# A change to a kernel

A Trainium2 kernel in raw Bass. Each change is traced through the code before it is run; then its result is given, and at the end why.

## The inputs

From the reference program:

~~~python
D_MODEL = 1024
BATCH = 1
SEQ = 512
DEPTH = 1
CTX_LEN = 256
GRID_W = 64
HEAD_DIM = 128
N_Q_HEADS = D_MODEL // HEAD_DIM
N_KV_HEADS = N_Q_HEADS // 4
GQA_GROUP = N_Q_HEADS // N_KV_HEADS
ROPE_AXIS_DIM = HEAD_DIM // 2
ROPE_THETA = 10000.0
Q_BLOCK = 128
CONV_DIM = D_MODEL
CONV_WIDTH = 31
PEER_HEADS = 8
PEER_N_KEYS = 128
PEER_EXPERTS = PEER_N_KEYS * PEER_N_KEYS
PEER_TOPK = 16
PEER_KEY_DIM = 256
PEER_HALF = PEER_KEY_DIM // 2
PEER_CHUNK = 128
N_MOD = 6
EPS = 1e-6
Q_W = N_Q_HEADS * HEAD_DIM
KV_W = N_KV_HEADS * HEAD_DIM
IN_SPLITS = (Q_W, Q_W + KV_W, Q_W + 2 * KV_W, Q_W + 2 * KV_W + 2 * CONV_DIM, Q_W + 2 * KV_W + 2 * CONV_DIM + D_MODEL)
IN_W = IN_SPLITS[-1] + D_MODEL
N_MIXERS = 4
HEAD_DIM_2 = 64
N_Q_HEADS_2 = D_MODEL // HEAD_DIM_2
N_KV_HEADS_2 = 4
GQA_GROUP_2 = N_Q_HEADS_2 // N_KV_HEADS_2
ATTN_Q_DIM = N_Q_HEADS_2 * HEAD_DIM_2
ATTN_KV_DIM = N_KV_HEADS_2 * HEAD_DIM_2
ATTN_IN_DIM = ATTN_Q_DIM + 2 * ATTN_KV_DIM
SWA_WINDOW = 128
def setup_inputs(seed=0):
    out = dict(first_inputs(seed))
    for name, value in second_inputs(seed + 1).items():
        if name != "x":
            out[name + "_2"] = value
    return out
def setup_inputs(seed=0):
    import zlib
    import numpy as np
    out = dict(_drawn_inputs(seed))
    spreads = {}
    factors = {'ctx': 4.949,
     'b_mod': 3.969,
     'norm1_g': 2.966,
     'q_norm_g': 8.0,
     'k_norm_g': 8.0,
     'conv_b': 8.0,
     'conv_ln_g': 3.062,
     'conv_ln_b': 8.0,
     'norm_mix_2': 5.83,
     'norm_ffn_2': 4.054,
     'swa_sinks_2': 30.808}
    for name, (base, spread) in spreads.items():
        noise = np.random.default_rng([zlib.crc32(name.encode()), seed]).standard_normal(out[name].shape)
        drawn = base * np.exp(spread * noise) if base else spread * noise
        out[name] = __import__('jax').numpy.asarray(drawn.astype(out[name].dtype))
    for name, factor in factors.items():
        out[name] = (out[name] * factor).astype(out[name].dtype)
    return out
~~~

## The kernel

This version passes the check below. Parts that the changes do not touch are left out, as marked.

~~~python
from contextlib import ExitStack
import concourse.bass as bass
from concourse import mybir
F32 = mybir.dt.float32
F32R = mybir.dt.float32r
BF16 = mybir.dt.bfloat16
U32 = mybir.dt.uint32
ACT = mybir.ActivationFunctionType
ALU = mybir.AluOpType
AX = mybir.AxisListType
P = 128
D = 1024
KT = D // P
T = 512
TT = T // P
CTX = 256
S1 = T + CTX
ST = S1 // P
NH, NKV = 8, 2
TAPS = 31
PAD = TAPS // 2
GW = T + 2 * PAD
# ... lines 23 to 25 left out
NK = 128
NH2, NKV2, HD2 = 16, 4, 64
FF = 2816
# ... lines 29 to 36 stand in the diff
AO = Q + NH
CO = AO + 2 * KT
WO = CO + 2 * KT
WQ = WO + KT
EU = WQ + HP
# ... lines 42 to 44 left out
GU = SO + KT
DN = GU + 2 * FT
PANELS = DN + FT
# ... lines 48 to 54 stand in the diff
_at = 0
for _name, _n in (("b_mod", MOD_N), ("norm1", KT), ("norm2", KT), ("final1", KT), ("conv_w", KT * TAPS),
                  ("conv_b", KT), ("ln_g", KT), ("ln_b", KT), ("q_g", 1), ("k_g", 1), ("mix", KT), ("ffn", KT),
                  ("final2", KT), ("c", 2 * KT), ("sinks", NH2), ("slopes", NH2), ("ident", P), ("ones", P),
                  ("perm", P), ("iota", P), ("zero", 1)):
    SMALL[_name] = (_at, _n)
    _at += _n
SMALL_N = _at
ARENA = 20736
A_G = 0
A_CONV = A_G + KT * GW
A_K = A_CONV + KT * T
A_V = A_K + NKV * S1
A_Q = A_V + ST * 2 * P
# ... lines 69 to 75 stand in the diff
A_ROT = A_QN + 2 * T
A_VF = A_ROT + 2 * T
# ... lines 78 to 83 stand in the diff
A_STAGE = (0, 8192)
A_V1 = 8192
A_I1 = A_V1 + 64 * TOPK
# ... lines 87 to 95 left out
assert A_KEYS + HP * P <= 16384 and A_BF + T // 2 <= ARENA
A_WR, A_GR, A_Z = 0, 4 * T, 8 * T
A_Q2 = 0
A_K2 = A_Q2 + 8 * T
# ... lines 100 to 106 stand in the diff
        def sb(name, shape, dt=F32):
            return ctx.enter_context(nc.sbuf_tensor(name, shape, dt))
        def sem(name):
            return ctx.enter_context(nc.semaphore(name))
        x = sb("x", [P, KT, T])
        raw = sb("raw", [P, RAW, D])
        whi = sb("whi", [P, SPLIT, D], F32R)
        wlo = sb("wlo", [P, SPLIT, D], F32R)
# ... lines 115 to 118 left out
        sm = sb("sm", [P, SMALL_N])
        mod = sb("mod", [P, MOD_N, 2])
        gs1 = sb("gs1", [P, KT])
        gs1c = sb("gs1c", [P, KT])
        gs2 = sb("gs2", [P, KT])
        c_act = sb("c_act", [P, KT, 2])
        iota_b = sb("iota_b", [P, P], BF16)
        tiny = sb("tiny", [P, 64])
        sq = sb("sq", [P, 2, T])
        rstd = sb("rstd", [P, T])
        nt = sb("nt", [P, 2, T])
        ar = sb("ar", [P, ARENA])
        ps = ctx.enter_context(nc.psum_tensor("ps", [P, 8, T], F32))
        def area(at, *dims):
            n = 1
            for d in dims:
                n *= d
            v = ar[:, at:at + n]
            if len(dims) == 2:
                v = v.rearrange("p (a b) -> p a b", a=dims[0])
            elif len(dims) == 3:
                v = v.rearrange("p (a b c) -> p a b c", a=dims[0], b=dims[1])
            return v
        def col(name, i=0, n=1):
            at = SMALL[name][0] + i
            return sm[:, at:at + n]
        ident, ones, perm = col("ident", 0, P), col("ones", 0, P), col("perm", 0, P)
        f32 = lambda ap: ap.bitcast(F32)
        landed = [sem(f"landed{i}") for i in range(RAW)]
        hi_ready = sem("hi_ready")
        lo_ready = sem("lo_ready")
        used = sem("used")
# ... lines 151 to 158 stand in the diff
        x_ready = sem("x_ready")
# ... lines 160 to 165 stand in the diff
        qs_ready, sc_ready, top_ready, mx_ready, p_ready, rs_ready, pn_ready, pt_ready, pt_done, pv_ready, ohi_ready, o_ready = (
            sem(n) for n in ("qs_ready", "sc_ready", "top_ready", "mx_ready", "p_ready", "rs_ready", "pn_ready", "pt_ready",
                             "pt_done", "pv_ready", "ohi_ready", "o_ready"))
        cv_sum, cv_mu, cv_xc, cv_sq, cv_used, cv_var, cv_rt, cv_rstd, cv_t, cv_act, cv_hi, cv_ready = (
            sem(n) for n in ("cv_sum", "cv_mu", "cv_xc", "cv_sq", "cv_used", "cv_var", "cv_rt", "cv_rstd", "cv_t",
                             "cv_act", "cv_hi", "cv_ready"))
        co_mul = sem("co_mul")
        mhi_ready, m_ready = sem("mhi_ready"), sem("m_ready")
        qk_ready, s_ready, s_done = sem("qk_ready"), sem("s_ready"), sem("s_done")
        lv1, lv2, soft, soft_d, soft_e, ijw_t, ijw = (sem(n) for n in ("lv1", "lv2", "soft", "soft_d", "soft_e", "ijw_t", "ijw"))
        hot_ready, w_ready, w_staged = (sem(n) for n in ("hot_ready", "w_ready", "w_staged"))
        w_out = [sem(f"w_out{i}") for i in range(2)]
        ge_out = [sem(f"ge_out{i}") for i in range(4)]
        wg_in = [sem(f"wg_in{i}") for i in range(4)]
        z_ready, zhi_ready, zlo_ready, y_done = (sem(n) for n in ("z_ready", "zhi_ready", "zlo_ready", "y_done"))
        v2_feat, v2_turned, v2_done = sem("v2_feat"), sem("v2_turned"), sem("v2_done")
        sc2, bias2, mx2, nmx2, e2, snk2, den2, rec2, pn2, pt2, ptc2, pv2, ohi2, o2 = (
            sem(n) for n in ("sc2", "bias2", "mx2", "nmx2", "e2", "snk2", "den2", "rec2", "pn2", "pt2", "ptc2",
                             "pv2", "ohi2", "o2"))
        act_done, dhi_ready, dlo_ready, y2_done, out_done = (
            sem(n) for n in ("act_done", "dhi_ready", "dlo_ready", "y2_done", "out_done"))
        g_pad = area(A_G, KT, GW)
        conv = area(A_CONV, KT, T)
        kT = area(A_K, NKV, S1)
        v_tok = area(A_V, ST, 2 * P)
        qT = area(A_Q, NH, T)
        v_feat = area(A_VF, NKV, S1)
        q_slot = nt
# ... lines 194 to 199 stand in the diff
        prob = area(A_P, 2, S1)
        probT = area(A_PT, 2, ST, P)
        merged = area(A_M, KT, T)
# ... lines 203 to 212 left out
        hot = [v[:, :, :].rearrange("p a b -> p (a b)").bitcast(BF16).rearrange("p (t k n) -> p t k n", t=4, k=4)
               for v in (sq, nt)]
        tok_w = [q_key[:, 0, :], q_key[:, 1, :], rstd[:, :]]
        w_bf = area(A_BF, T // 2).bitcast(BF16)
        q2 = area(A_Q2, 8, T)
        k2 = area(A_K2, 2, T)
# ... lines 219 to 232 stand in the diff
            sp.dma_start(sm[:, :], small).then_inc(small_in, 16)
            def load(g, u):
                sp.dma_start(raw[:, u, :], panels[g]).then_inc(landed[u], 16)
            def load_dyn(i, g0, u):
                sp.wait_ge(lo_ready, i * 4 + (g0 + u - RAW + 1 - U))
                send(i, g0, u)
# ... lines 239 to 283 stand in the diff
            sp.dma_start(keys, keys_d).then_inc(keys_in, 16)
            with sp.Fori(1, (EV - WQ) // 4) as i:
                for u in range(4):
                    load_dyn(i, WQ, u)
            def load_wg(i, u):
                sp.dma_start(w_ring[:, u, :], w_d[bass.ds(i * 4 + u, 1)].rearrange("a p n -> (a p) n")).then_inc(wg_in[u], 16)
                sp.dma_start(ge_ring[:, u, :], ge_d[bass.ds(i * 4 + u, 1)].rearrange("a p n -> (a p) n")).then_inc(wg_in[u], 16)
            for done in w_out:
                sp.wait_ge(done, 16 * 4)
            for u in range(4):
                sp.wait_ge(ge_out[u], 16)
# ... lines 295 to 297 left out
            for done in ge_out:
                sp.wait_ge(done, 16 * (NK // 4))
# ... lines 300 to 315 left out
        def _(pe):
            def panel(g, u, bank, hi, lo, free, ready=None):
# ... lines 318 to 327 left out
                last.then_inc(used, 1)
            def strips(first, count, hi, lo, after=None, ready=None):
# ... lines 330 to 337 left out
                if count > 4:
                    with pe.Fori(1, count // 4) as i:
                        four(i)
            def norm_stats(n, src_width=T):
                for k in range(KT):
# ... lines 343 to 363 stand in the diff
                w_l = wlo[:, wu % SPLIT, k * P:(k + 1) * P]
                pe.matmul(bank, w_h, hi, start=first, stop=False)
                pe.matmul(bank, w_h, lo, start=False, stop=False)
                return pe.matmul(bank, w_l, hi, start=False, stop=last)
            def head_stats(n, slot, width=T):
                pe.wait_ge(ksq, n + 1)
                if not isinstance(n, int) or n:
                    pe.wait_ge(krt, n)
                pe.matmul(ps[:, 4, 0:width], ones, sq[:, slot, 0:width], start=True, stop=True).then_inc(kstat, 1)
            def head_rot(m, slot, normed):
# ... lines 374 to 376 left out
                pe.matmul(ps[:, 5, :], perm, q_n[:, slot, :], start=True, stop=True).then_inc(krot, 1)
            def kv_panel(u):
                g = KV + u
                pe.wait_ge(lo_ready, g + (1 - U))
                pe.wait_ge(bank_free, r_of(g) + 1)
# ... lines 382 to 422 left out
            pe.wait_ge(bank_free, r_of(AO) + 4)
            def att_scores(i, s):
                hu, t = s // TT % 2, s % TT
                b = 2 * (t % 2)
                if t == 0:
                    pe.wait_ge(qs_ready, i * 2 + (s // TT + 1))
                pe.matmul(ps[:, b, :], q_slot[:, hu, t * P:(t + 1) * P], kT[:, hu, 0:T], start=True, stop=True)
                pe.matmul(ps[:, b + 1, 0:CTX], q_slot[:, hu, t * P:(t + 1) * P], kT[:, hu, T:S1], start=True,
                          stop=True).then_inc(sc_ready, 1)
# ... lines 432 to 444 stand in the diff
                last.then_inc(pt_ready, 1)
                if ahead:
                    att_scores(i, s + 2)
                pe.wait_ge(pt_done, n + 1)
                if t == 0:
                    pe.wait_ge(o_ready, i * 2 + (hu + 1))
# ... lines 451 to 458 left out
            with pe.Fori(1, NH // 2 - 1) as i:
                for s in range(2 * TT):
                    att_step(i, s)
            for s in range(2 * TT):
                att_step(NH // 2 - 1, s, s + 2 < 2 * TT)
            pe.wait_ge(o_ready, NH + 2)
            with pe.Fori(0, 2 * KT // 4) as i:
# ... lines 466 to 472 stand in the diff
            last.then_inc(cv_sum, 1)
            for k in range(KT):
                pe.wait_ge(cv_sq, k + 1)
                pe.matmul(ps[:, 5, :], ones, sq[:, k % 2, :], start=(k == 0), stop=(k == KT - 1)).then_inc(cv_used, 1)
            pe.wait_ge(cv_ready, KT)
            with pe.Fori(0, 2 * KT // 4) as i:
# ... lines 479 to 484 stand in the diff
            def key_scores(i, u):
                for v in ((u - 1,) if 0 < u < 4 else (3,) if u == 4 else ()):
                    pe.wait_ge(qk_ready, i * 4 + (v + 1))
                    if not isinstance(i, int) or i:
                        pe.wait_ge(s_done, i * 4 + (v - 3))
                    for t in range(TT):
                        last = pe.matmul(ps[:, 4 + v, t * P:(t + 1) * P], q_key[:, v % 2, t * P:(t + 1) * P],
                                         keys[:, bass.ds(i * 4 + v, 1), :], start=True, stop=True)
# ... lines 493 to 496 left out
            for a in range(3):
                src = ij[:, a, :] if a < 2 else best.rearrange("p a b -> p (a b)")
# ... lines 499 to 549 left out
            pe.wait_ge(bank_free, r_of(SO) + 4)
            pe.wait_ge(v2_done, 2)
            groups = [(b, kt, half) for b in range(TT) for kt in range(2) for half in range(2)]
            def swa_scores(n):
                b, kt, half = groups[n]
                rows_ = slice(half * HD2, (half + 1) * HD2)
                if n >= 2:
                    pe.wait_ge(bias2, 4 * (n - 1))
                for r in range(4):
                    dst = ps[:, 2 * (n % 2) + r // 2, (r % 2) * 256 + (P if b == 0 else 0):(r % 2) * 256 + 256]
                    last = pe.matmul(dst, q2[rows_, kt * 4 + r, b * P:(b + 1) * P],
                                     k2[rows_, kt, max(b - 1, 0) * P:(b + 1) * P], start=True, stop=True)
                last.then_inc(sc2, 1)
            def swa_turn(n):
                b, kt, half = groups[n]
                tiles = (1,) if b == 0 else (0, 1)
                pe.wait_ge(pn2, n + 1)
                if n:
# ... lines 568 to 574 stand in the diff
                tiles = (1,) if b == 0 else (0, 1)
                pe.wait_ge(ptc2, n + 1)
                if n >= 2:
                    pe.wait_ge(o2, n - 1)
                rows_ = slice(half * HD2, (half + 1) * HD2)
                kv = 2 * kt + half
                for s in tiles:
# ... lines 582 to 593 stand in the diff
            norm_stats(5)
            strips(GU, 2 * FT, a_hi, a_lo, ready=(h_ready, 4 * KT))
            pe.wait_ge(bank_free, r_of(DN) + 4)
# ... lines 597 to 607 left out
        def _(act):
            def hi(g, u, i=None):
                act.wait_ge(landed[u % RAW], (g // 4 + rounds(g)) * 16 if i is None else i)
# ... lines 611 to 806 left out
            norm_sq(4, x)
            norm_hi(3, a_hi, lambda k: col("zero"))
# ... lines 809 to 823 stand in the diff
                if b == 0:
                    act.activation(p2T[:, 1, :], ps[:, 5, :], ACT.Copy).then_inc(ptc2, 1)
                else:
                    act.activation(p2T[:, :, :], ps[:, 4:6, :], ACT.Copy).then_inc(ptc2, 1)
            def swa_hi(n):
                b, kt, half = groups[n]
# ... lines 830 to 870 left out
        def _(dve):
# ... lines 872 to 876 left out
            def done(i, first, u):
                dve.wait_ge(used, i * 4 + (first + u + 1))
            def step(i, first, u):
                lo_next(i, first, u)
                dve.wait_ge(used, i * 4 + (first + u + 1))
            def norm_rstd(n, r=rstd[:, :]):
                dve.wait_ge(rt_ready, n + 1)
                dve.reciprocal(r, r).then_inc(rstd_ready, 1)
                dve.wait_ge(rstd_ready, n + 1)
            def norm_apply(m, src, gain, shift, hi_, lo_, width=T, r=rstd[:, :]):
                def low(k):
                    dve.wait_ge(nhi_ready, m * KT + k + 1)
                    dve.scalar_tensor_tensor(lo_[:, k, 0:width], nt[:, k % 2, 0:width], shift(k), f32(hi_[:, k, 0:width]),
                                             ALU.add, ALU.subtract).then_inc(h_ready, 1)
                for k in range(KT):
# ... lines 892 to 895 left out
                        dve.wait_ge(h_ready, m * KT)
                    dve.scalar_tensor_tensor(nt[:, k % 2, 0:width], src[:, k, 0:width], gain(k), r,
# ... lines 898 to 909 stand in the diff
            dve.wait_ge(used, U)
# ... lines 911 to 943 stand in the diff
                dve.wait_ge(krstd, n + 1)
                dve.scalar_tensor_tensor(dst, src, gain, rstd[:, 0:width], ALU.mult, ALU.mult).then_inc(kn, 1)
                dve.wait_ge(kn, n + 1)
            def head_turn(m, slot, dst):
                dve.tensor_tensor(q_rot[:, 0, :], q_n[:, slot, :], cos, ALU.mult).then_inc(kcos, 1)
                dve.wait_ge(krot, m + 1)
                dve.tensor_tensor(q_rot[:, 1, :], ps[:, 5, :], sin, ALU.mult).then_inc(ksin, 1)
                dve.wait_ge(kcos, m + 1)
                dve.wait_ge(ksin, m + 1)
                dve.tensor_tensor(dst, q_rot[:, 0, :], q_rot[:, 1, :], ALU.add).then_inc(k_done, 1)
# ... lines 954 to 956 left out
            dve.sem_inc(bank_free, 1)
# ... lines 958 to 985 left out
            def att_max(i, s):
# ... lines 987 to 989 left out
                dve.tensor_reduce(tiny[:, 4 + t:5 + t], ps[:, 2 * (t % 2):2 * (t % 2) + 2, :].rearrange("p a b -> p (a b)")[:, 0:S1],
                                  AX.X, ALU.max).then_inc(top_ready, 1)
                dve.wait_ge(top_ready, n + 1)
                dve.tensor_scalar(tiny[:, t:t + 1], tiny[:, 4 + t:5 + t], -(P ** -0.5), None, ALU.mult).then_inc(mx_ready, 1)
            def att_lo(m, h, hu):
                dve.wait_ge(ohi_ready, m + 1)
                at = bass.ds(h, 1) if not isinstance(h, int) else slice(h, h + 1)
                dve.tensor_tensor(b_lo[:, at, :], ps[:, 6 + hu, :].unsqueeze(1), f32(b_hi[:, at, :]), ALU.subtract).then_inc(o_ready, 1)
            def att_step(i, s, ahead=True, more=True):
# ... lines 999 to 1001 left out
                dve.reciprocal(tiny[:, 12 + t:13 + t], tiny[:, 8 + t:9 + t]).then_inc(rs_ready, 1)
                dve.wait_ge(rs_ready, n + 1)
                dve.tensor_scalar(prob[:, t % 2, :], prob[:, t % 2, :], tiny[:, 12 + t:13 + t], None, ALU.mult).then_inc(pn_ready, 1)
                if t == 0 and hu == 0:
                    att_queries(i + NH // 2, 1)
                elif t == 0 and more:
# ... lines 1008 to 1013 stand in the diff
                    att_lo(i * 2 - 1, i + (NH // 2 - 1), 1)
            att_queries(0, 0)
            att_max(0, 0)
            att_max(0, 1)
            for s in range(2 * TT):
                att_step(0, s)
            with dve.Fori(1, NH // 2 - 1) as i:
                for s in range(2 * TT):
                    att_step(i, s)
# ... lines 1023 to 1041 stand in the diff
            for k in range(KT):
                dve.tensor_tensor(conv[:, k, :], conv[:, k, :], nt[:, 0, :], ALU.subtract).then_inc(cv_xc, 1)
            dve.wait_ge(cv_rt, 1)
            dve.reciprocal(rstd[:, :], rstd[:, :]).then_inc(cv_rstd, 1)
            dve.wait_ge(cv_rstd, 1)
            dve.wait_ge(cv_xc, KT)
            for k in range(KT + 1):
                if k < KT:
                    if k >= 2:
                        dve.wait_ge(cv_act, k - 1)
                    dve.tensor_tensor(nt[:, k % 2, :], conv[:, k, :], rstd[:, :], ALU.mult).then_inc(cv_t, 1)
                if k:
                    dve.wait_ge(cv_hi, k)
# ... lines 1055 to 1060 stand in the diff
                        dve.wait_ge(gate_ready, p + (2 * KT + 1))
                        dve.tensor_tensor(nt[:, u // 2, :], sq[:, u // 2, :], ps[:, u, :], ALU.mult).then_inc(co_mul, 1)
# ... lines 1063 to 1068 stand in the diff
            def add_to_x(first, count, gain, ready0, arrived):
                with dve.Fori(0, count // 4) as i:
                    for u in range(4):
                        arrived(i, first, u)
                        n = i * 4 + u
                        xn = x[:, bass.ds(n, 1), :]
                        if gain is None:
                            dve.tensor_tensor(xn, ps[:, u, :], xn, ALU.add).then_inc(x_ready, 1)
                        else:
                            dve.scalar_tensor_tensor(xn, ps[:, u, :], mod[:, bass.ds(n + gain, 1), 0], xn, ALU.mult, ALU.add).then_inc(x_ready, 1)
                        dve.wait_ge(x_ready, n + (ready0 + 1))
                        dve.sem_inc(bank_free, 1)
# ... lines 1081 to 1138 left out
            at = lambda c, o: A + c * words + o
# ... lines 1140 to 1201 left out
            def one_hot(n, v):
                for t in range(4):
                    at = bass.ds(n * 4 + t, 1) if not isinstance(n, int) else slice(n * 4 + t, n * 4 + t + 1)
# ... lines 1205 to 1215 left out
            def weigh(i, u):
                n = i * 4 + u
                slot, times = u % 4, u // 4
# ... lines 1219 to 1251 left out
            for u in range(2):
                dve.wait_ge(used, SW + u + 1)
                dve.tensor_copy(k2[:, u, :], ps[:, u, :]).then_inc(bank_free, 1)
            for u in range(2):
                dve.wait_ge(used, SW + u + 3)
                dve.tensor_copy(v2_feat_sb[:, u, :], ps[:, 2 + u, :]).then_inc(v2_feat, 1)
            dve.wait_ge(v2_feat, 2)
            dve.sem_inc(bank_free, 2)
# ... lines 1260 to 1262 left out
            with dve.Fori(0, 2) as i:
                for u in range(4):
                    step(i, SW + 4, u)
                    dve.tensor_scalar(q2[:, bass.ds(i * 4 + u, 1), :], ps[:, u, :], HD2 ** -0.5, None, ALU.mult).then_inc(bank_free, 1)
# ... lines 1267 to 1303 stand in the diff
                dve.wait_ge(ohi2, n + 1)
                at = slice(b * P, (b + 1) * P)
                dve.tensor_tensor(b_lo[rows_, kt * 4:kt * 4 + 4, at], ps[rows_, 6 + n % 2, :].rearrange("p (r t) -> p r t", r=4),
                                  f32(b_hi[rows_, kt * 4:kt * 4 + 4, at]), ALU.subtract).then_inc(o2, 1)
            dve.wait_ge(dist_in, 16)
            dve.wait_ge(bank_free, r_of(SO) + 4)
# ... lines 1310 to 1344 left out
            for k in range(KT):
                dve.tensor_tensor(x[:, k, :], ps[:, k, :], x[:, k, :], ALU.add).then_inc(y2_done, 1)
            norm_rstd(6)
            dve.wait_ge(y2_done, KT)
            for k in range(KT):
                dve.scalar_tensor_tensor(x[:, k, :], x[:, k, :], col("final2", k), rstd[:, :], ALU.mult, ALU.mult).then_inc(out_done, 1)
        @block.gpsimd
        def _(pool):
            nc.gpsimd.memset(g_pad[:, :, 0:PAD], 0.0)
            nc.gpsimd.memset(g_pad[:, :, PAD + T:GW], 0.0).then_inc(pad_ready, 1)
            pool.wait_ge(small_in, 16)
            def lo(g, u):
                pool.wait_ge(hi_ready, g + (1 - U))
                nc.gpsimd.tensor_tensor(wlo[:, u % SPLIT, :], raw[:, u % RAW, :], f32(whi[:, u % SPLIT, :]), ALU.subtract).then_inc(lo_ready, 1)
            with pool.Fori(0, (AO - U) // 4) as i:
                for u in range(4):
                    lo(i * 4 + (U + u), u)
            lo(AO, 0)
# ... lines 1363 to 1369 stand in the diff
                    nc.gpsimd.tensor_tensor(tmp, g_pad[:, n, j:j + T], col("conv_w", n * TAPS + j).to_broadcast([P, T]),
                                            ALU.mult).then_inc(pool_mul, 1)
                    pool.wait_ge(pool_mul, i * TAPS + j + 1)
                    nc.gpsimd.tensor_tensor(conv[:, n, :], tmp, conv[:, n, :] if j else col("conv_b", n).to_broadcast([P, T]),
                                            ALU.add).then_inc(pool_tap, 1)
            with pool.Fori(0, (EV - AO) // 4) as i:
                for u in range(4):
                    lo(i * 4 + (AO + 1 + u), u + 1)
def kernel(**inputs):
# ... lines 1379 to 1393 left out
    conv_a, conv_b = w_in[qkv:qkv + KT], w_in[qkv + KT:qkv + 2 * KT]
# ... lines 1395 to 1415 left out
    for d in range(P):
        first = d % half < quarter
        perm[d + quarter if first else d - quarter, d] = -1.0 if first else 1.0
    gap = (P + np.arange(P))[:, None] - np.arange(2 * P)[None, :]
    dist = np.where((gap >= 0) & (gap < P), gap, 1e30).astype(f)
    dist = np.stack([dist, np.full_like(dist, 1e30)], axis=1)
    slopes = -np.exp2(-8.0 * np.arange(1, NH2 + 1, dtype=f) / NH2).astype(f)
    wide = lambda v: np.broadcast_to(v, (P, v.shape[-1]))
    parts = {
        "b_mod": tiles(a["b_mod"][0]), "norm1": tiles(a["norm1_g"][0]), "norm2": tiles(a["norm2_g"][0]),
        "final1": tiles(a["final_norm_g"]), "conv_w": a["conv_dw"][0].T.reshape(KT, P, TAPS).transpose(1, 0, 2).reshape(P, -1),
        "conv_b": tiles(a["conv_b"][0]), "ln_g": tiles(a["conv_ln_g"][0]), "ln_b": tiles(a["conv_ln_b"][0]),
# ... lines 1428 to 1447 left out
~~~

## The check

Each version is built for the chip and then run in the instruction-level simulator with its race detector on. The run must end, and the outputs must be finite and agree with the reference within bounds. A version can fail by a data race, a semaphore race, a deadlock, NaN or inf, wrong values, a read of memory that it has not written, or a refusal by the build. The simulator fills memory that was never written with NaN and refuses most reads of bytes that still belong to an earlier tile.

## Change 1, to the kernel above

~~~diff
--- before.py
+++ after.py
@@ -29,8 +29,9 @@
 FT = FF // P
 EPS = 1e-6
 MOD_N = 6 * KT
+RAW_SLOTS = 4
 MOD1 = 2 * KT
-MOD_RING = KT
+MOD_RING = RAW_SLOTS
 U = MOD1
 KV = U + 2 * KT
 Q = KV + 4
@@ -48,7 +49,7 @@
 E_SOFT = 52
 E_TURN = 52
 E_W = 56
-RAW = 4
+RAW = RAW_SLOTS
 SPLIT = 2
 BANKS = 4
 SMALL = {}
@@ -69,7 +70,7 @@
 A_TMP = A_Q + NH * T
 A_X = A_TMP + T
 A_MOD = A_CONV
-A_XCTX = A_X
+A_XCTX = A_MOD + (MOD1 - MOD_RING) * D
 A_COS = A_X
 A_SIN = A_COS + T
 A_QN = A_SIN + T
@@ -78,6 +79,9 @@
 A_P = A_X
 A_PT = A_P + 2 * S1
 A_M = A_X
+A_MOD2 = A_K
+A_FOLD = A_MOD2 + RAW_SLOTS * D
+assert A_FOLD + 4 * P <= A_TMP
 A_XEND = A_X + 4608
 assert A_XEND <= ARENA
 A_S = 0
@@ -100,7 +104,7 @@
 A_V2 = A_K2 + 2 * T
 A_DIST = A_V2 + TT * 2 * P
 A_S2 = A_DIST + 2 * 256
-A_PT2 = A_S2 + 2 * 1024
+A_PT2 = A_S2 + 3 * 1024
 A_FF = 0
 def build(nc, panels, mod2_d, small, xT_d, ctxT_d, rope_d, keys_d, dist_d, w_d, ge_d, out):
     with ExitStack() as ctx:
@@ -151,8 +155,11 @@
         bank_free = sem("bank_free")
         small_in, x_in, ctx_in, rope_in, keys_in, dist_in = (
             sem(n) for n in ("small_in", "x_in", "ctx_in", "rope_in", "keys_in", "dist_in"))
-        c_ready, mod_done, mod2_used = sem("c_ready"), sem("mod_done"), sem("mod2_used")
-        mod_in = [sem(f"mod_in{i}") for i in range(2)]
+        c_ready, mod_done = sem("c_ready"), sem("mod_done")
+        mod_in = [sem(f"mod_in{i}") for i in range(3)]
+        folds = sem("folds")
+        folds2, summed2 = sem("folds2"), sem("summed2")
+        mod2_in = [sem(f"mod2_in{i}") for i in range(4)]
         sq_ready, sq_used, rt_ready, rstd_ready = (
             sem(n) for n in ("sq_ready", "sq_used", "rt_ready", "rstd_ready"))
         nt_ready, nhi_ready, h_ready = (sem(n) for n in ("nt_ready", "nhi_ready", "h_ready"))
@@ -160,6 +167,7 @@
         gate_ready, pair_done = sem("gate_ready"), sem("pair_done")
         pad_ready, tap_done, pool_mul, pool_tap = (
             sem(n) for n in ("pad_ready", "tap_done", "pool_mul", "pool_tap"))
+        tap5_done = sem("tap5_done")
         ksq, kstat, krt, krstd, kn, krot, kcos, ksin, k_done = (
             sem(n) for n in ("ksq", "kstat", "krt", "krstd", "kn", "krot", "kcos", "ksin", "k_done"))
         v_feat_ready, v_turned, v_done = sem("v_feat_ready"), sem("v_turned"), sem("v_done")
@@ -194,6 +202,9 @@
         x_ctx = area(A_XCTX, KT, CTX)
         rstd_c = area(A_XCTX + KT * CTX, CTX)
         mod_panels = area(A_MOD, MOD1 - MOD_RING, D)
+        fold1 = nt[:, :, :].rearrange("p a b -> p (a b)").rearrange("p (s c n) -> p s c n", s=4, c=2)
+        mod2_ring = area(A_MOD2, RAW, D)
+        fold2 = area(A_FOLD, 4, P)
         cos, sin = area(A_COS, T), area(A_SIN, T)
         q_n = area(A_QN, 2, T)
         q_rot = area(A_ROT, 2, T)
@@ -219,14 +230,13 @@
         v2 = area(A_V2, TT, 2 * P)
         v2_feat_sb = area(A_S2, 2, T)
         dist = area(A_DIST, 2, 256)
-        s2 = area(A_S2, 2, 1024)
+        s2 = area(A_S2, 3, 1024)
         p2T = area(A_PT2, 2, 512)
         hid = area(A_FF, FT, T)
         def r_of(g):
             return g - U if g < EV else g - U - NK
         def rounds(g):
-            return 1 + (MOD_RING - MOD1) // RAW + ((MOD_N - MOD1) // RAW if g > AO else 0)
-        MOD2_ROUND = AO // RAW + rounds(AO)
+            return 1 + (MOD_RING - MOD1) // RAW
         block = ctx.enter_context(nc.Block())
         @block.sync
         def _(sp):
@@ -239,45 +249,46 @@
             def send(i, g0, u):
                 sp.dma_start(raw[:, (g0 + u) % RAW, :],
                              panels[bass.ds(i * 4 + (g0 + u), 1)].rearrange("a p n -> (a p) n")).then_inc(landed[(g0 + u) % RAW], 16)
-            sp.dma_start(x[:, :, :], xT_d).then_inc(x_in, 16)
             for u in range(RAW):
                 load(u, u)
-            sp.dma_start(x_ctx, ctxT_d).then_inc(ctx_in, 16)
-            for h in range(2):
+            def load_mod(h):
                 at = slice(MOD_RING + h * RAW, MOD_RING + (h + 1) * RAW)
                 sp.dma_start(mod_panels[:, h * RAW:(h + 1) * RAW, :], panels[at].rearrange("a p n -> p a n")).then_inc(mod_in[h], 16)
+            load_mod(0)
+            load_mod(1)
+            sp.dma_start(x[:, :, :], xT_d).then_inc(x_in, 16)
+            load_mod(2)
+            sp.dma_start(x_ctx, ctxT_d).then_inc(ctx_in, 16)
             for u in range(RAW):
                 sp.wait_ge(used, u + 1)
-                load(RAW + u, u)
-            for u in range(RAW):
-                sp.wait_ge(used, MOD1 - RAW + u + 1)
                 load(U + u, u)
             with sp.Fori(0, (KV - U - RAW) // 4) as i:
                 for u in range(4):
                     load_dyn(i, U + RAW, u)
             sp.wait_ge(h_ready, 2 * KT)
             sp.dma_start(area(A_COS, 2, T), rope_d).then_inc(rope_in, 16)
-            with sp.Fori(0, (AO - KV) // 4) as i:
+            with sp.Fori(0, (CO + RAW - KV) // 4) as i:
                 for u in range(4):
                     load_dyn(i, KV, u)
-            load_dyn(0, AO, 0)
-            def load_mod2(i, u):
-                sp.dma_start(raw[:, (u + 1) % 4, :], mod2_d[bass.ds(i * 4 + u, 1)].rearrange("a p n -> (a p) n")).then_inc(landed[(u + 1) % 4], 16)
-            for u in range(4):
-                sp.wait_ge(lo_ready, AO - 3 + u + 1 - U)
-                load_mod2(0, u)
-            with sp.Fori(1, (MOD_N - MOD1) // 4) as i:
-                for u in range(4):
-                    sp.wait_ge(mod2_used, i * 4 + (u - 3))
-                    load_mod2(i, u)
-            for u in range(4):
-                sp.wait_ge(mod2_used, MOD_N - MOD1 - 3 + u)
-                send(0, AO + 1, u)
-            for u in range(1, 4):
-                load_dyn(0, AO + 4, u)
-            with sp.Fori(0, (WQ - AO - 8) // 4) as i:
-                for u in range(4):
-                    load_dyn(i, AO + 8, u)
+            def load_mod2(n, slot):
+                sp.dma_start(mod2_ring[:, slot, :], mod2_d[bass.ds(n, 1)].rearrange("a p n -> (a p) n")).then_inc(mod2_in[slot], 16)
+            sp.wait_ge(o_ready, NH + 2)
+            for n in range(4):
+                load_mod2(n, n)
+            def co_load(i, u, beside=True):
+                load_dyn(i, CO + RAW, u)
+                if beside:
+                    sp.wait_ge(folds2, i * 64 + (u + 1) * 16)
+                    for c in range(2):
+                        load_mod2(i * 8 + (2 * u + c + 4), (2 * u + c) % 4)
+            with sp.Fori(0, 3) as i:
+                for u in range(4):
+                    co_load(i, u)
+            for u in range(4):
+                co_load(3, u, u < 2)
+            with sp.Fori(0, (WQ - WO - RAW) // 4) as i:
+                for u in range(4):
+                    load_dyn(i, WO + RAW, u)
             for u in range(4):
                 load_dyn(0, WQ, u)
             sp.wait_ge(h_ready, 3 * KT)
@@ -343,21 +354,29 @@
                     pe.wait_ge(sq_ready, n * KT + k + 1)
                     pe.matmul(ps[:, 4, 0:src_width], ones, sq[:, k % 2, 0:src_width], start=(k == 0),
                               stop=(k == KT - 1)).then_inc(sq_used, 1)
-            norm_stats(0)
-            pe.wait_ge(rt_ready, 1)
-            norm_stats(1, CTX)
-            pe.wait_ge(c_ready, 1)
-            for n in (*range(RAW), *range(MOD_RING, MOD1), *range(RAW, MOD_RING)):
-                if n < MOD_RING:
-                    pe.wait_ge(landed[n % RAW], (n // RAW + 1) * 16)
-                    src = raw[:, n % RAW, :]
-                else:
-                    pe.wait_ge(mod_in[(n - MOD_RING) // RAW], 16)
-                    src = mod_panels[:, n - MOD_RING, :]
+            def mod_panel(n, src):
                 for k in range(KT):
                     last = pe.matmul(ps[:, 7, 2 * n:2 * n + 2], src[:, k * P:(k + 1) * P], c_act[:, k, :],
                                      start=(k == 0), stop=(k == KT - 1))
                 last.then_inc(used, 1)
+            def mod_sums(h):
+                for n in range(MOD_RING + h * RAW, MOD_RING + (h + 1) * RAW):
+                    pe.wait_ge(folds, (n - MOD_RING + 1) * 2 * KT)
+                    for c in range(2):
+                        last = pe.matmul(ps[:, 7, 2 * n + c:2 * n + c + 1], fold1[:, n % 4, c, :], ones[:, 0:1], start=True, stop=True)
+                    last.then_inc(used, 1)
+            pe.wait_ge(c_ready, 1)
+            for n in range(MOD_RING):
+                pe.wait_ge(landed[n], 16)
+                mod_panel(n, raw[:, n, :])
+            mod_sums(0)
+            norm_stats(0)
+            pe.wait_ge(mod_in[2], 16)
+            for n in range(MOD_RING + 2 * RAW, MOD1):
+                mod_panel(n, mod_panels[:, n - MOD_RING, :])
+            mod_sums(1)
+            pe.wait_ge(rt_ready, 1)
+            norm_stats(1, CTX)
             strips(U, 2 * KT, a_hi, a_lo, ready=(h_ready, 0))
             def split3(bank, wu, k, hi, lo, first, last):
                 w_h = whi[:, wu % SPLIT, k * P:(k + 1) * P]
@@ -432,13 +451,6 @@
             def att_step(i, s, ahead=True):
                 n = i * (2 * TT) + s
                 hu, t = s // TT, s % TT
-                pe.wait_ge(landed[(t + 1) % 4], (i * 2 + (MOD2_ROUND + (s + 1) // 4)) * 16)
-                if not isinstance(n, int) or n:
-                    pe.wait_ge(pt_done, n)
-                for k in range(KT):
-                    last = pe.matmul(ps[:, 5, bass.ds(i * (4 * TT) + (3 * P + 2 * s), 2)], raw[:, (t + 1) % 4, k * P:(k + 1) * P], c_act[:, k, :],
-                                     start=(k == 0), stop=(k == KT - 1))
-                last.then_inc(mod2_used, 1)
                 pe.wait_ge(pn_ready, n + 1)
                 for j in range(ST):
                     last = pe.transpose(ps[:, 4 + j // 3, (j % 3) * P:(j % 3 + 1) * P], prob[:, t % 2, j * P:(j + 1) * P], ident)
@@ -466,7 +478,8 @@
                 for u in range(4):
                     hi, lo = (a_hi, a_lo) if u % 2 == 0 else (b_hi, b_lo)
                     panel(i * 4 + (AO + u), u, ps[:, u, :], hi, lo, i * 4 + (r_of(AO) + u + 1))
-            pe.wait_ge(tap_done, 6 * TAPS)
+            pe.wait_ge(tap_done, 5 * TAPS)
+            pe.wait_ge(tap5_done, TAPS)
             pe.wait_ge(pool_tap, 2 * TAPS)
             for k in range(KT):
                 last = pe.matmul(ps[:, 4, :], ones, conv[:, k, :], start=(k == 0), stop=(k == KT - 1))
@@ -479,6 +492,10 @@
                 for u in range(4):
                     hi, lo = (a_hi, a_lo) if u % 2 == 0 else (b_hi, b_lo)
                     panel(i * 4 + (CO + u), u, ps[:, u, :], hi, lo, i * 4 + (r_of(CO) + u + 1))
+                    pe.wait_ge(folds2, i * 64 + (u + 1) * 16)
+                    for c in range(2):
+                        pe.matmul(ps[:, 6, bass.ds(i * 8 + (2 * u + c), 1)], fold2[:, (2 * u + c) % 4, :], ones[:, 0:1],
+                                  start=True, stop=True).then_inc(summed2, 1)
             strips(WO, KT, a_hi, a_lo, ready=(m_ready, 0))
             norm_stats(2)
             pe.wait_ge(keys_in, 16)
@@ -568,7 +585,7 @@
                     pe.wait_ge(ptc2, n)
                 for s in tiles:
                     for r in range(4):
-                        last = pe.transpose(ps[:, 4 + s, r * P:(r + 1) * P], s2[:, n % 2, r * 256 + s * P:r * 256 + (s + 1) * P], ident)
+                        last = pe.transpose(ps[:, 4 + s, r * P:(r + 1) * P], s2[:, n % 3, r * 256 + s * P:r * 256 + (s + 1) * P], ident)
                 last.then_inc(pt2, 1)
             def swa_values(n):
                 b, kt, half = groups[n]
@@ -582,12 +599,12 @@
                     last = pe.matmul(ps[rows_, 6 + n % 2, :], v2[:, b - 1 + s, kv * HD2:(kv + 1) * HD2], p2T[:, s, :],
                                      start=(s == tiles[0]), stop=(s == 1))
                 last.then_inc(pv2, 1)
-            swa_scores(0)
-            swa_scores(1)
+            for n in range(3):
+                swa_scores(n)
             for n in range(len(groups)):
                 swa_turn(n)
-                if n + 2 < len(groups):
-                    swa_scores(n + 2)
+                if n + 3 < len(groups):
+                    swa_scores(n + 3)
                 swa_values(n)
             pe.wait_ge(o2, len(groups))
             strips(SO, KT, b_hi, b_lo)
@@ -809,15 +826,12 @@
             only_panels(SW, 12)
             groups = [(b, kt, half) for b in range(TT) for kt in range(2) for half in range(2)]
             def swa_exp(n):
-                o = 32 * (n % 2)
-                act.wait_ge(nmx2, n + 1)
+                o = 16 * (n % 3)
+                act.wait_ge(nmx2, 2 * (n + 1))
                 for r in range(4):
-                    last = act.activation(s2[:, n % 2, r * 256:(r + 1) * 256], s2[:, n % 2, r * 256:(r + 1) * 256], ACT.Exp,
-                                          bias=tiny[:, o + 4 + r:o + 5 + r], accum_out=tiny[:, o + 8 + r:o + 9 + r])
-                    last.then_inc(e2, 1)
-                for r in range(4):
-                    h = 8 * groups[n][1] + 4 * groups[n][2] + r
-                    act.activation(tiny[:, o + 12 + r:o + 13 + r], col("sinks", h), ACT.Exp, bias=tiny[:, o + 4 + r:o + 5 + r]).then_inc(snk2, 1)
+                    act.activation(s2[:, n % 3, r * 256:(r + 1) * 256], s2[:, n % 3, r * 256:(r + 1) * 256], ACT.Exp,
+                                   bias=tiny[:, o + 4 + r:o + 5 + r], accum_out=tiny[:, o + 8 + r:o + 9 + r]).then_inc(e2, 1)
+                act.activation(tiny[:, o + 12:o + 16], tiny[:, o + 12:o + 16], ACT.Exp).then_inc(snk2, 1)
             def swa_out(n):
                 b, kt, half = groups[n]
                 act.wait_ge(pt2, n + 1)
@@ -898,12 +912,29 @@
                                              ALU.mult, ALU.mult).then_inc(nt_ready, 1)
                 low(KT - 2)
                 low(KT - 1)
+            def fold(chains_, sem_, base):
+                count = len(chains_)
+                for k in range(KT):
+                    for c, (dst, src, cond) in enumerate(chains_):
+                        w, by = src[:, k * P:(k + 1) * P], c_act[:, k, cond:cond + 1]
+                        if k == 0:
+                            dve.tensor_scalar(dst, w, by, None, ALU.mult).then_inc(sem_, 1)
+                        else:
+                            dve.wait_ge(sem_, base + ((k - 1) * count + c + 1))
+                            dve.scalar_tensor_tensor(dst, w, by, dst, ALU.mult, ALU.add).then_inc(sem_, 1)
+            dve.wait_ge(c_ready, 1)
+            for n in range(MOD_RING, MOD_RING + 2 * RAW):
+                if n % 4 == 0:
+                    dve.wait_ge(mod_in[n // 4 - 1], 16)
+                if n >= MOD_RING + RAW:
+                    dve.wait_ge(used, n - RAW + 1)
+                fold([(fold1[:, n % 4, c, :], mod_panels[:, n - MOD_RING, :], c) for c in range(2)], folds, (n - MOD_RING) * 2 * KT)
             norm_rstd(0)
             norm_rstd(1, rstd_c)
             def add_bias(src, first, last, gains):
-                n = last - first
-                dve.tensor_tensor(mod[:, first:last, :], src.rearrange("p (n c) -> p n c", c=2),
-                                  col("b_mod", first, n).unsqueeze(2).to_broadcast([P, n, 2]), ALU.add).then_inc(mod_done, 1)
+                n, cs = last - first, src.shape[-1] // (last - first)
+                dve.tensor_tensor(mod[:, first:last, 0:cs], src.rearrange("p (n c) -> p n c", c=cs),
+                                  col("b_mod", first, n).unsqueeze(2).to_broadcast([P, n, cs]), ALU.add).then_inc(mod_done, 1)
                 dve.wait_ge(mod_done, 1 if first == 0 else 4)
                 for dst, at, c, gname in gains:
                     dve.scalar_tensor_tensor(dst[:, :], mod[:, at:at + KT, c], 1.0, col(gname, 0, KT), ALU.add, ALU.mult).then_inc(mod_done, 1)
@@ -911,33 +942,34 @@
             add_bias(ps[:, 7, 0:2 * MOD1], 0, MOD1, ((gs1, KT, 0, "norm1"), (gs1c, KT, 1, "norm1")))
             dve.sem_inc(bank_free, BANKS)
             dve.sem_inc(o_ready, 2)
+            dve.sem_inc(summed2, 4)
             dve.wait_ge(mod_done, 3)
             norm_apply(0, x, lambda k: gs1[:, k:k + 1], lambda k: mod[:, k, 0:1], a_hi, a_lo)
             norm_apply(1, x_ctx, lambda k: gs1c[:, k:k + 1], lambda k: mod[:, k, 1:2], b_hi, b_lo, CTX, rstd_c)
-            def taps(i, odd, lo_tap, hi_tap):
-                for j in range(lo_tap, hi_tap):
-                    n = i * TAPS + (odd * (KT // 2) * TAPS + j)
-                    acc = conv[:, bass.ds(i * 2 + odd, 1), :]
-                    src = g_pad[:, bass.ds(i * 2 + odd, 1), j:j + T]
-                    w = sm[:, bass.ds(i * (2 * TAPS) + (SMALL["conv_w"][0] + odd * TAPS + j), 1)]
-                    if j == 0:
-                        b = sm[:, bass.ds(i * 2 + (SMALL["conv_b"][0] + odd), 1)]
-                        dve.tensor_scalar(acc, src, w, b, ALU.mult, ALU.add).then_inc(tap_done, 1)
-                    else:
-                        dve.wait_ge(tap_done, n)
-                        dve.scalar_tensor_tensor(acc, src, w, acc, ALU.mult, ALU.add).then_inc(tap_done, 1)
+            def tap(tile, j, done_, n, first):
+                at = slice(tile, tile + 1) if isinstance(tile, int) else bass.ds(tile, 1)
+                src = g_pad[:, at, j:j + T] if isinstance(j, int) else g_pad[:, at, bass.ds(j, T)]
+                w = sm[:, bass.ds(tile * TAPS + j + SMALL["conv_w"][0], 1)]
+                acc = conv[:, at, :]
+                if first:
+                    b = sm[:, bass.ds(tile + SMALL["conv_b"][0], 1)]
+                    dve.tensor_scalar(acc, src, w, b, ALU.mult, ALU.add).then_inc(done_, 1)
+                else:
+                    dve.wait_ge(done_, n)
+                    dve.scalar_tensor_tensor(acc, src, w, acc, ALU.mult, ALU.add).then_inc(done_, 1)
             dve.wait_ge(pad_ready, 1)
-            with dve.Fori(0, KT // 2) as i:
-                for u in range(4):
+            with dve.Fori(0, 2) as i:
+                for u in range(KT):
                     if u % 2:
-                        done(i, U, u)
-                        p = i * 2 + u // 2
+                        p = i * (KT // 2) + u // 2
+                        dve.wait_ge(used, i * KT + (U + u + 1))
                         dve.wait_ge(gate_ready, p + 1)
-                        dve.tensor_tensor(g_pad[:, bass.ds(p, 1), PAD:PAD + T], sq[:, u // 2, :], ps[:, u - 1, :],
+                        dve.tensor_tensor(g_pad[:, bass.ds(p, 1), PAD:PAD + T], sq[:, u // 2 % 2, :], ps[:, (u - 1) % 4, :],
                                           ALU.mult).then_inc(pair_done, 1)
                         dve.wait_ge(pair_done, p + 1)
                         dve.sem_inc(bank_free, 2)
-                        taps(i, 0, u // 2 * 16, min(u // 2 * 16 + 16, TAPS))
+                        for j in range(u // 2 * 8, min(u // 2 * 8 + 8, TAPS)):
+                            tap(i, j, tap_done, i * TAPS + j, j == 0)
             def head_norm(n, src, gain, dst, width=T):
                 dve.wait_ge(krt, n + 1)
                 dve.reciprocal(rstd[:, 0:width], rstd[:, 0:width]).then_inc(krstd, 1)
@@ -1008,6 +1040,8 @@
                     att_queries(i + 1, 0)
                 if ahead:
                     att_max(i, s + 2)
+                if not isinstance(n, int) or n < TAPS:
+                    tap(2, n, tap_done, n + 2 * TAPS, isinstance(n, int) and n == 0)
                 if t == 1 and hu:
                     att_lo(i * 2, i, 0)
                 elif t == 1 and (not isinstance(i, int) or i):
@@ -1023,19 +1057,18 @@
             for s in range(2 * TT):
                 att_step(NH // 2 - 1, s, s + 2 < 2 * TT, False)
             att_lo(NH - 1, NH - 1, 1)
-            dve.wait_ge(mod2_used, MOD_N - MOD1)
-            add_bias(ps[:, 5, 3 * P:3 * P + 2 * (MOD_N - MOD1)], MOD1, MOD_N, ((gs2, 4 * KT, 0, "norm2"),))
-            dve.wait_ge(mod_done, 5)
-            with dve.Fori(0, 2) as i:
-                for u in range(KT):
-                    if u % 2:
-                        p = i * (KT // 2) + u // 2
-                        dve.wait_ge(used, i * KT + (AO + u + 1))
-                        dve.wait_ge(gate_ready, p + (KT + 1))
-                        dve.tensor_tensor(merged[:, bass.ds(p, 1), :], sq[:, u // 2 % 2, :], ps[:, u % 4, :], ALU.mult).then_inc(co_mul, 1)
-                        dve.wait_ge(co_mul, p + 1)
-                        dve.sem_inc(bank_free, 2)
-                        taps(i, 1, u // 2 * 8, min(u // 2 * 8 + 8, TAPS))
+            for p in range(KT):
+                dve.wait_ge(used, AO + 2 * p + 2)
+                dve.wait_ge(gate_ready, KT + p + 1)
+                dve.tensor_tensor(merged[:, p, :], sq[:, p % 2, :], ps[:, 2 * p % 4 + 1, :], ALU.mult).then_inc(co_mul, 1)
+                dve.wait_ge(co_mul, p + 1)
+                dve.sem_inc(bank_free, 2)
+                for n in range(4):
+                    for j in (p % 4 * 8 + 2 * n, p % 4 * 8 + 2 * n + 1):
+                        if j < TAPS:
+                            tap(3 + p // 4, j, tap_done, (3 + p // 4) * TAPS + j, j == 0)
+                    if p * 4 + n < TAPS:
+                        tap(5, p * 4 + n, tap5_done, p * 4 + n, p * 4 + n == 0)
             dve.wait_ge(cv_sum, 1)
             dve.tensor_scalar(nt[:, 0, :], ps[:, 4, :], 1.0 / D, None, ALU.mult).then_inc(cv_mu, 1)
             dve.wait_ge(cv_mu, 1)
@@ -1055,6 +1088,12 @@
                     dve.tensor_tensor(b_lo[:, k - 1, :], sq[:, (k - 1) % 2, :], f32(b_hi[:, k - 1, :]), ALU.subtract).then_inc(cv_ready, 1)
             with dve.Fori(0, KT // 2) as i:
                 for u in range(4):
+                    n = i * 8 + 2 * u
+                    dve.wait_ge(summed2, n + 2)
+                    for c in range(2):
+                        slot = (2 * u + c) % 4
+                        dve.wait_ge(mod2_in[slot], i * 32 + (u // 2 + 1) * 16)
+                    fold([(fold2[:, (2 * u + c) % 4, :], mod2_ring[:, (2 * u + c) % 4, :], 0) for c in range(2)], folds2, n * KT)
                     if u % 2:
                         done(i, CO, u)
                         p = i * 2 + u // 2
@@ -1063,6 +1102,9 @@
                         dve.wait_ge(co_mul, p + (KT + 1))
                         dve.sem_inc(bank_free, 2)
                         dve.tensor_tensor(merged[:, bass.ds(p, 1), :], merged[:, bass.ds(p, 1), :], nt[:, u // 2, :], ALU.add).then_inc(pair_done, 1)
+            dve.wait_ge(summed2, MOD_N - MOD1 + 4)
+            add_bias(ps[:, 6, 0:MOD_N - MOD1], MOD1, MOD_N, ((gs2, 4 * KT, 0, "norm2"),))
+            dve.wait_ge(mod_done, 5)
             for k in range(KT):
                 dve.wait_ge(mhi_ready, k + 1)
                 dve.tensor_tensor(a_lo[:, k, :], merged[:, k, :], f32(a_hi[:, k, :]), ALU.subtract).then_inc(m_ready, 1)
@@ -1267,37 +1309,38 @@
             groups = [(b, kt, half) for b in range(TT) for kt in range(2) for half in range(2)]
             def swa_bias(n):
                 b, kt, half = groups[n]
-                o = 32 * (n % 2)
+                o = 16 * (n % 3)
                 dve.wait_ge(sc2, n + 1)
-                if n >= 2:
-                    dve.wait_ge(pt2, n - 1)
+                if n >= 3:
+                    dve.wait_ge(pt2, n - 2)
                 if b == 0:
                     for r in range(4):
                         h = 8 * kt + 4 * half + r
-                        dve.tensor_scalar(s2[:, n % 2, r * 256:r * 256 + P], dist[:, 1, 0:P], col("slopes", h), None, ALU.mult)
+                        dve.tensor_scalar(s2[:, n % 3, r * 256:r * 256 + P], dist[:, 1, 0:P], col("slopes", h), None, ALU.mult)
                 for r in range(4):
                     h = 8 * kt + 4 * half + r
                     at = P if b == 0 else 0
-                    dve.scalar_tensor_tensor(s2[:, n % 2, r * 256 + at:(r + 1) * 256], dist[:, 0, at:256], col("slopes", h),
+                    dve.scalar_tensor_tensor(s2[:, n % 3, r * 256 + at:(r + 1) * 256], dist[:, 0, at:256], col("slopes", h),
                                              ps[:, 2 * (n % 2) + r // 2, (r % 2) * 256 + at:(r % 2) * 256 + 256],
                                              ALU.mult, ALU.add).then_inc(bias2, 1)
                 dve.wait_ge(bias2, 4 * (n + 1))
-                dve.tensor_reduce(tiny[:, o:o + 4], s2[:, n % 2, :].rearrange("p (r n) -> p r n", r=4), AX.X, ALU.max).then_inc(mx2, 1)
+                dve.tensor_reduce(tiny[:, o:o + 4], s2[:, n % 3, :].rearrange("p (r n) -> p r n", r=4), AX.X, ALU.max).then_inc(mx2, 1)
                 dve.wait_ge(mx2, 2 * n + 1)
                 h = 8 * kt + 4 * half
                 dve.tensor_tensor(tiny[:, o:o + 4], tiny[:, o:o + 4], col("sinks", h, 4), ALU.max).then_inc(mx2, 1)
                 dve.wait_ge(mx2, 2 * n + 2)
                 dve.tensor_scalar(tiny[:, o + 4:o + 8], tiny[:, o:o + 4], -1.0, None, ALU.mult).then_inc(nmx2, 1)
+                dve.tensor_tensor(tiny[:, o + 12:o + 16], col("sinks", h, 4), tiny[:, o:o + 4], ALU.subtract).then_inc(nmx2, 1)
             def swa_norm(n):
-                o = 32 * (n % 2)
+                o = 16 * (n % 3)
                 dve.wait_ge(e2, 4 * (n + 1))
-                dve.wait_ge(snk2, 4 * (n + 1))
-                dve.tensor_tensor(tiny[:, o + 16:o + 20], tiny[:, o + 8:o + 12], tiny[:, o + 12:o + 16], ALU.add).then_inc(den2, 1)
+                dve.wait_ge(snk2, n + 1)
+                dve.tensor_tensor(tiny[:, o + 8:o + 12], tiny[:, o + 8:o + 12], tiny[:, o + 12:o + 16], ALU.add).then_inc(den2, 1)
                 dve.wait_ge(den2, n + 1)
-                dve.reciprocal(tiny[:, o + 20:o + 24], tiny[:, o + 16:o + 20]).then_inc(rec2, 1)
+                dve.reciprocal(tiny[:, o + 12:o + 16], tiny[:, o + 8:o + 12]).then_inc(rec2, 1)
                 dve.wait_ge(rec2, n + 1)
-                pr = s2[:, n % 2, :].rearrange("p (r n) -> p r n", r=4)
-                dve.tensor_tensor(pr, pr, tiny[:, o + 20:o + 24].unsqueeze(2).to_broadcast([P, 4, 256]), ALU.mult).then_inc(pn2, 1)
+                pr = s2[:, n % 3, :].rearrange("p (r n) -> p r n", r=4)
+                dve.tensor_tensor(pr, pr, tiny[:, o + 12:o + 16].unsqueeze(2).to_broadcast([P, 4, 256]), ALU.mult).then_inc(pn2, 1)
             def swa_lo(n):
                 b, kt, half = groups[n]
                 rows_ = slice(half * HD2, (half + 1) * HD2)
@@ -1363,7 +1406,7 @@
             tmp = area(A_TMP, T)
             pool.wait_ge(pair_done, KT)
             for i in range(2):
-                n = 2 * i + 5
+                n = i + 6
                 for j in range(TAPS):
                     if i or j:
                         pool.wait_ge(pool_tap, i * TAPS + j)
~~~

### Trace

1. Hunks in order.
- MOD_RING goes 8 to 4. A_XCTX moves behind 12 mod panels. A_MOD2 and A_FOLD are new, and A_PT2 is shifted by a third s2 slot.
- Semaphores: mod2_used goes; mod_in has three; folds, folds2, summed2, mod2_in and tap5_done are new. Views fold1 (over nt), mod2_ring and fold2 are new; rounds() loses its second term.
- SP: mod loads precede x; U panels reuse raw; mod2 loads move beside CO.
- PE: mod panels precede norm_stats; mod_sums is new; mod2 matmuls leave attention; CO gets bank 6 sums; SWA scores run three ahead.
- ACT: swa_exp uses n%3 and one sink exp.
- DVE: fold, add_bias with cs, a new tap schedule, folds beside CO, and three-slot swa_bias and swa_norm.
- Pool: tiles i+6.

2. Arena words. A_CONV = 8*542 = 4336, A_K = 8432, A_V = 9968, A_Q = 11504, A_TMP = 15600, A_X = 16112. mod_panels span 4336..16624, x_ctx 16624..18672, rstd_c to 18928. v_feat ends at 20720, below 20736. The pads memset by Pool stay below 4336. Can rope at 16112 overwrite mod panels? SP waits `h_ready, 2 * KT`, which follows DVE's `wait_ge(used, U)`, so both PE and DVE reads are over. That same wait precedes every conv, kT or qT write.

3. Panel count. MOD1 = U = 16, KV = 32, Q = 36, AO = 44, CO = 60, WO = 76, WQ = 84. SP loads 0..3, then 16..19 after used 1..4, then 20..31, then `(CO + RAW - KV) // 4` = 8 trips for 32..63, co_load 64..79, and one trip 80..83. rounds = 1 + (-12)//4 = -2, so g=16 waits 2*16 and g=45 waits 9*16. landed[1] by then has panel 1 plus 17,21..45, which is 9. Agreement. Any use of a literal round in the hidden ACT lines is not visible.

4. First mod fold. DVE: n=4..11, mod_in[0] at 4, mod_in[1] at 8. Each panel gives 16 increments. Chain wait at k=1,c=0 is base+1, at k=7,c=1 base+14, each the previous link. fold1 is [P,4,2,128] over nt's 1024 words. Slot reuse: n=8 waits used 5, which is panels 0..3 plus sum 4; n=11 waits 8. PE does sums 4..7 (folds 16..64), panels 12..15 (used 12), then sums 8..11 (folds 80..128), used 16. No cycle. norm_apply writes nt only after used 16. The value is right: fold[p,m] sums src*c over k, then ones sums over p. Each bank 7 sum is a lone start=True, and the Trainium skill's PSUM page says the clear touches bits, not data, so finished columns remain.

5. Does moving `c_ready` ahead of norm_stats(0) deadlock? If ACT squared x before forming c_act, its two-slot sq would block on PE. That ACT order is left out. SP sends small first and x later, which makes c first natural, but no printed line closes this; it stays a residual risk.

6. U taps. i=0,1; u=1,3,5,7: banks 0,2,0,2, sq slots 0,1,0,1, p = 0..7. Tile i gets j 0..7, 8..15, 16..23, 24..30, waiting tap_done i*31+j. g_pad tile 0 exists after pair_done 1; tile 1 after pair_done 2, before trip i=1. Count after: 62.

7. Attention taps. n=0 is first; n=1 waits 63; dynamic n 8..23 waits n+62; last n=30 waits 92; n=31 is skipped. Columns end at 30+512 = 542 = GW. Tile 2 sits in conv, apart from kT. Removed PE block: its `pt_done, n` wait protected banks 4 and 5, but the previous step's `pt_done, n + 1` already precedes the next transposes.

8. AO. p=0 waits used 46 and reads bank 1; p=1 bank 3; p=7 used 60. Tiles 3 and 4 continue at tap_done 93 and 124, ending at 155. tile 5: p*4+n 0..30 on its own semaphore, chain waits correct. PE waits 155, 31 and Pool's 62. Pool covers tiles 6 and 7, so all eight are covered. merged at A_X starts after attention's final reads.

9. mod2 ring: 8432..12528, fold2 to 13040, below Pool's tmp at 15600. It overlays kT, v_tok and part of qT. Is any of these still read? SP waits `o_ready, NH + 2`; the tenth increment is the last att_lo, after PE's last value matmul and DVE's last att_queries. Closed. Refill: step s=4i+u waits folds2 16(s+1), then loads 2s+4 and 2s+5 into the two slots just folded; last ones are 30 and 31 at s=13. DVE waits (2i+u//2+1)*16 on mod2_in: s=0 16, s=2 32, s=15 128. Each slot has eight loads, 128.

10. Folds versus sums. summed2 starts at 4; s=0 waits 2, s=1 waits 4, s=2 waits 6, so slots 0 and 1 were summed. s=15 waits 32. PE after panel s waits 16(s+1) and adds two. Final 36 matches `MOD_N - MOD1 + 4`. The credit of 4 precedes any fold, hence any PE increment, so no count can be met by the wrong one.

11. Cycle across SP, PE and DVE? Fold s needs SP step s-2, which needs lo of panel 58+s, whose split slot needs used from panel 56+s, already run by PE. PE's sum s needs fold s, issued by DVE before its done(s). Banks free in pairs before panel s+4. It moves.

12. Bank 6 in CO is written by PE after o_ready, read by add_bias after 36, and next used for key scores behind m_ready, which DVE gives after the read. cs = 1 writes mod[:,16:48,0:1]; later printed uses take column 0. mod_done goes 3, 4, 5. First printed use of these columns is gs2 in `add_bias`, behind mod_done 4; the update after WO comes later.

13. SWA. s2 spans 6656..9728, p2T to 10752, inside the arena. v2_feat_sb is slot 0 only, and scores follow v2_done 2. scores(2) waits bias2 4, which frees banks 0 and 1; scores(n+3) waits 4(n+2). bias(n) waits pt2 n-2, the transposes of n-3. For b=0 both halves of the new slot are written. The DVE and ACT driver loops are left out, but a two-ahead driver meets every wait: bias(n+2) needs scores(n+2), which PE issues in trip n-1.

14. tiny: offsets 0, 16, 32, ending at 48. o+12 holds sink-max, then its exp, then the reciprocal; swa_norm waits e2 and snk2 first, and nmx2 counts 2 per group. bias(n+3) rewrites these only after pt2, which follows pn2. The denominators match the old formula.

15. Weighing. The riskiest visible access is the mod2 DMA over kT, v_tok and qT, closed by `sp.wait_ge(o_ready, NH + 2)`. The fold slots are closed by used and summed2. What remains is the hidden ACT start order, a possible deadlock without printed evidence. The forecast is that the version passes.

Verdict before the run: it passes the check (chance of passing: 82 in 100).

### Result

The version passed the check.

## Why change 1 passed

A near version deadlocked:

~~~text
DeadlockException: Deadlock detected!
simulate(): machine quiescent with 51 timeline(s) still parked — deadlock:
  core 0 I-12020: parked on SemWait { wait: SyncWait { sync_type: semaphore, id: 104, ant_name: Some("hi_ready"), wait_mode: sem_ge_reg, wait_value: None, wait_reg: Some("Pool_tmp_12017") }, receive_overhead_ns: 35 }
  core 0 I-12050: parked on SemWait { wait: SyncWait { sync_type: semaphore, id: 105, ant_name: Some("lo_ready"), wait_mode: sem_ge_reg, wait_value: None, wait_reg: Some("SP_tmp_182") }, receive_overhead_ns: 0 }
[cut]
~~~

From that version to this one:

~~~diff
--- before.py
+++ after.py
@@ -1064,10 +1064,10 @@
                 dve.wait_ge(co_mul, p + 1)
                 dve.sem_inc(bank_free, 2)
-                for j in range(p % 4 * 8, min(p % 4 * 8 + 8, TAPS)):
-                    tap(3 + p // 4, j, tap_done, (3 + p // 4) * TAPS + j, j == 0)
-                    j5 = p * 4 + j % 8 // 2
-                    if j % 2 and j5 < TAPS:
-                        tap(5, j5, tap5_done, j5, j5 == 0)
-            tap(5, TAPS - 1, tap5_done, TAPS - 1, False)
+                for n in range(4):
+                    for j in (p % 4 * 8 + 2 * n, p % 4 * 8 + 2 * n + 1):
+                        if j < TAPS:
+                            tap(3 + p // 4, j, tap_done, (3 + p // 4) * TAPS + j, j == 0)
+                    if p * 4 + n < TAPS:
+                        tap(5, p * 4 + n, tap5_done, p * 4 + n, p * 4 + n == 0)
             dve.wait_ge(cv_sum, 1)
             dve.tensor_scalar(nt[:, 0, :], ps[:, 4, :], 1.0 / D, None, ALU.mult).then_inc(cv_mu, 1)
~~~

The easiest place to break is the tap chain of tile 5, interleaved with tiles 3 and 4 on its own semaphore. In `tap`, every link but the first runs `dve.wait_ge(done_, n)`, so tap j of tile 5 needs exactly j earlier increments of `tap5_done`. This version issues tap `p * 4 + n` under its own test `if p * 4 + n < TAPS`, giving 0 to 30 without a gap. At p=3, n=3 only j=30 is left for tile 3, yet tap 15 of tile 5 is still issued.

The near version tied tile 5 to odd j: `if j % 2 and j5 < TAPS`. At p=3, j stops at 30, so the odd values are 25, 27 and 29, and j5 is 12, 13 and 14. Tap 15 is missing. At p=4, j=1, tap 16 waits for 16 while 15 increments exist, and the only later ones stand behind it on the same DVE queue. DVE stops and frees no further banks. PE then likely stalls, and the weight pipeline behind it. The message shows Pool parked on `hi_ready` and SP on `lo_ready`. The printed part does not show the DVE wait, so that link is likely, though the count follows from the code.

On a chip. No chip run of this version is shown, and a pass in the simulator leaves that open.

The trace in hindsight. The forecast was right. Step 8 decided it: it ran tile 5 as p*4+n from 0 to 30 and called its chain waits correct, which is where the near version failed, though the last step ranked the mod2 DMA as the riskiest access. Step 1 is loose in two places: `load_mod(2)` is sent after x, and PE runs panels 12 to 15 after `norm_stats(0)`; nothing later in the trace rests on either. Recounted and holding: landed[1] reaches 9 loads at g=45; folds ends at 128; tap_done at 155; each mod2_in at 128; summed2 at 36; s2 and p2T end at 10752. Step 5 left the ACT start order open because its lines are left out; the pass settles that it does not deadlock. Step 13 assumed a two-ahead DVE and ACT driver from left-out lines; the pass settles only that the real driver meets its waits in the simulator.

To carry over. When a chain that waits for its own exact tap count is interleaved with another chain's loop, list the indices issued in the trip where the host loop is cut short (here 31 taps in groups of 8). A link guarded by the host's index vanishes there, and the next link waits for ever on its own queue.
